# Moving the probability transpose of half the stick-breaking units of pairs 1 to 3 from the tensor engine to a 32×32 vector transpose plus a DRAM round trip, with a switched-off quarter-interleaved key layout and later forget-row loads

A Trainium2 kernel in Tile, reviewed for correctness before it was run.

## The reference

~~~python
import jax, jax.numpy as jnp
from jax import lax
import numpy as np
D_MODEL = 1024
BATCH = 1
SEQ = 1024
DEPTH = 1
CHUNK = 64
Q_BLOCK = 128
HEAD_DIM = 64
FOX_HEADS = 8
SB_HEADS = 8
FOX_WIDTH = FOX_HEADS * HEAD_DIM
SB_WIDTH = SB_HEADS * HEAD_DIM
MIX_WIDTH = FOX_WIDTH + SB_WIDTH
IN_SPLITS = (FOX_WIDTH, FOX_WIDTH, FOX_WIDTH, FOX_WIDTH, FOX_HEADS,
             SB_WIDTH, SB_WIDTH, SB_WIDTH, SB_WIDTH)
IN_WIDTH = 4 * FOX_WIDTH + FOX_HEADS + 4 * SB_WIDTH
DEEPNORM_ALPHA = (2.0 * DEPTH) ** 0.25
DEEPNORM_BETA = (8.0 * DEPTH) ** -0.25
LN_EPS = 1e-5
kernel_name = "hybrid_fox_stickbreaking_deepnorm_adaln"
def _layer_norm(x, gain=None, bias=None):
    xf = x.astype(jnp.float32)
    mu = jnp.mean(xf, axis=-1, keepdims=True)
    var = jnp.mean(jnp.square(xf - mu), axis=-1, keepdims=True)
    y = (xf - mu) * lax.rsqrt(var + LN_EPS)
    if gain is not None:
        y = y * gain.astype(jnp.float32) + bias.astype(jnp.float32)
    return y
def _split_columns(h):
    outs, off = [], 0
    for w in IN_SPLITS:
        outs.append(h[..., off:off + w])
        off += w
    return outs
def _to_heads(t, n_heads):
    b, s, _ = t.shape
    return t.reshape(b, s, n_heads, HEAD_DIM).transpose(0, 2, 1, 3)
def _from_heads(t):
    b, h, s, d = t.shape
    return t.transpose(0, 2, 1, 3).reshape(b, s, h * d)
def _fox_block(q, k, v, f_q, f_k, q_pos, k_pos):
    scale = HEAD_DIM ** -0.5
    s = jnp.einsum('bhqd,bhkd->bhqk', q, k).astype(jnp.float32) * scale
    s = s + (f_q[..., :, None] - f_k[..., None, :])
    causal = k_pos[None, :] <= q_pos[:, None]
    s = jnp.where(causal, s, -jnp.inf)
    p = jax.nn.softmax(s, axis=-1)
    return jnp.einsum('bhqk,bhkd->bhqd', p.astype(v.dtype), v)
def _stick_breaking_block(q, k, v, q_pos, k_pos):
    scale = HEAD_DIM ** -0.5
    z = jnp.einsum('bhqd,bhkd->bhqk', q, k).astype(jnp.float32) * scale
    strict = k_pos[None, :] < q_pos[:, None]
    log_beta = jax.nn.log_sigmoid(z)
    log_keep = jnp.where(strict, jax.nn.log_sigmoid(-z), 0.0)
    later = lax.cumsum(log_keep, axis=3, reverse=True) - log_keep
    w = jnp.where(strict, jnp.exp(log_beta + later), 0.0)
    return jnp.einsum('bhqk,bhkd->bhqd', w.astype(v.dtype), v)
def setup_inputs(seed: int = 0) -> dict:
    key = jax.random.key(seed)
    ks = jax.random.split(key, 16)
    x = jax.random.normal(ks[0], (BATCH, SEQ, D_MODEL), jnp.float32)
    c = jax.random.normal(ks[1], (BATCH, D_MODEL), jnp.float32)
    w_ada = jax.random.normal(ks[2], (DEPTH, D_MODEL, 3 * D_MODEL), jnp.float32) * (0.5 * D_MODEL ** -0.5)
    b_ada = 0.02 * jax.random.normal(ks[3], (DEPTH, 3 * D_MODEL), jnp.float32)
    col_scale = []
    for idx, w in enumerate(IN_SPLITS):
        is_value = idx in (2, 6)
        col_scale.append(jnp.full((w,), DEEPNORM_BETA if is_value else 1.0, jnp.float32))
    col_scale = jnp.concatenate(col_scale)
    w_in = jax.random.normal(ks[4], (DEPTH, D_MODEL, IN_WIDTH), jnp.float32) * (D_MODEL ** -0.5) * col_scale
    b_f = 2.0 + 0.5 * jax.random.normal(ks[5], (DEPTH, FOX_HEADS), jnp.float32)
    w_out = jax.random.normal(ks[6], (DEPTH, MIX_WIDTH, D_MODEL), jnp.float32) * (MIX_WIDTH ** -0.5) * DEEPNORM_BETA
    ln_g = 1.0 + 0.02 * jax.random.normal(ks[7], (DEPTH, D_MODEL), jnp.float32)
    ln_b = 0.02 * jax.random.normal(ks[8], (DEPTH, D_MODEL), jnp.float32)
    return {"x": x, "c": c, "w_ada": w_ada, "b_ada": b_ada, "w_in": w_in, "b_f": b_f,
            "w_out": w_out, "ln_g": ln_g, "ln_b": ln_b}
def reference(x, c, w_ada, b_ada, w_in, b_f, w_out, ln_g, ln_b):
    dtype = x.dtype
    seq = x.shape[1]
    n_blocks = seq // Q_BLOCK
    pos = jnp.arange(seq, dtype=jnp.int32)
    for layer in range(DEPTH):
        mod = jax.nn.silu(c) @ w_ada[layer] + b_ada[layer]
        shift = mod[:, :D_MODEL]
        scale = mod[:, D_MODEL:2 * D_MODEL]
        gate = mod[:, 2 * D_MODEL:]
        u = (_layer_norm(x) * (1.0 + scale[:, None, :].astype(jnp.float32))
             + shift[:, None, :].astype(jnp.float32)).astype(dtype)
        h = u @ w_in[layer]
        fq, fk, fv, fg, ff, sq, sk, sv, sg = _split_columns(h)
        log_f = jax.nn.log_sigmoid(ff.astype(jnp.float32) + b_f[layer].astype(jnp.float32))
        f_cum = jnp.cumsum(log_f, axis=1).transpose(0, 2, 1)
        fq, fk, fv = _to_heads(fq, FOX_HEADS), _to_heads(fk, FOX_HEADS), _to_heads(fv, FOX_HEADS)
        sq, sk, sv = _to_heads(sq, SB_HEADS), _to_heads(sk, SB_HEADS), _to_heads(sv, SB_HEADS)
        fox_out, sb_out = [], []
        for i in range(n_blocks):
            qs, ke = i * Q_BLOCK, (i + 1) * Q_BLOCK
            q_pos, k_pos = pos[qs:ke], pos[:ke]
            fox_out.append(_fox_block(fq[:, :, qs:ke], fk[:, :, :ke], fv[:, :, :ke],
                                      f_cum[:, :, qs:ke], f_cum[:, :, :ke], q_pos, k_pos))
            sb_out.append(_stick_breaking_block(sq[:, :, qs:ke], sk[:, :, :ke], sv[:, :, :ke],
                                                q_pos, k_pos))
        y_fox = _from_heads(jnp.concatenate(fox_out, axis=2)) * jax.nn.silu(fg)
        y_sb = _from_heads(jnp.concatenate(sb_out, axis=2)) * jax.nn.silu(sg)
        y = jnp.concatenate([y_fox, y_sb], axis=-1) @ w_out[layer]
        resid = DEEPNORM_ALPHA * x.astype(jnp.float32) + gate[:, None, :].astype(jnp.float32) * y.astype(jnp.float32)
        x = _layer_norm(resid, ln_g[layer], ln_b[layer]).astype(dtype)
    return x
_drawn_inputs = setup_inputs
def setup_inputs(seed=0):
    import zlib
    import numpy as np
    out = dict(_drawn_inputs(seed))
    spreads = {}
    factors = {'b_ada': 8.0, 'b_f': 64.0, 'ln_g': 8.19, 'ln_b': 8.56}
    for name, (base, spread) in spreads.items():
        noise = np.random.default_rng([zlib.crc32(name.encode()), seed]).standard_normal(out[name].shape)
        drawn = base * np.exp(spread * noise) if base else spread * noise
        out[name] = __import__('jax').numpy.asarray(drawn.astype(out[name].dtype))
    for name, factor in factors.items():
        out[name] = (out[name] * factor).astype(out[name].dtype)
    return out
~~~

## The kernel before

This version passed the check below.

Parts that the change does not touch are left out, as marked.

~~~python
from contextlib import ExitStack
import concourse.bass as bass
import concourse.tile as tile
from concourse import mybir
from concourse.masks import make_identity
from concourse._compat import with_exitstack
F32 = mybir.dt.float32
F32R = mybir.dt.float32r
AF = mybir.ActivationFunctionType
ALU = mybir.AluOpType
P = 128
SEQ = 1024
D = 1024
NB = 8
NPAIR = 8
HD = 64
EPS = 1e-5
ALPHA = 2.0 ** 0.25
SCALE = HD ** -0.5
MASKED = -1.0e30
BIG = 3.0e38
@with_exitstack
# ... lines 23 to 39 left out
):
    nc = tc.nc
    cp = ctx.enter_context(tc.tile_pool(name="const", bufs=1))
    sb = ctx.enter_context(tc.tile_pool(name="sb", bufs=1))
    ps = ctx.enter_context(tc.tile_pool(name="ps", bufs=1, space=bass.MemoryType.PSUM))
    dr = ctx.enter_context(tc.tile_pool(name="dr", bufs=1, space=bass.MemoryType.DRAM))
    def big(tag, bufs, name, dt=F32, shape=None):
        return sb.tile(shape or [P, 1024], dt, tag=tag, bufs=bufs, name=name)
    def att_tile(name, dt=F32):
        return big("att", 6, name, dt)
    def pt_tile(which, name, dt=F32R, shape=None):
        return big("pth" if which == 0 else "ptl", 3, name, dt, shape)
    def acc_tile(name):
        return ps.tile([P, 512], F32, tag="acc", bufs=2, name=name)
    def pv_tile(name, other=False):
        return ps.tile([P, 512], F32, tag="fl" if other else "pv", bufs=1, name=name)
    def t_tile(name):
        return ps.tile([P, 512], F32, tag="T", bufs=2, name=name)
    def s_tile(name):
        return ps.tile([P, 2, 512], F32, tag="S", bufs=1, name=name)
    RING = 5
    WARM = (1, 1, 0, 0, 0)
    NORM_ON = {6: nc.vector, 7: nc.vector}
    FROW = 12
    SPACE = 5
    GATE = 3
    CASTS_FIRST = (2, 7)
# ... lines 67 to 70 left out
        return stack
    ident = cp.tile([P, P], F32, tag="ident", name="ident")
    make_identity(nc, ident)
    causal = cp.tile([P, P], F32, tag="causal", name="causal")
    nc.gpsimd.memset(causal, 0.0)
    nc.gpsimd.affine_select(out=causal, in_=causal, pattern=[[-1, P]], base=0,
                            channel_multiplier=1, compare_op=ALU.is_ge, fill=MASKED)
    ones = cp.tile([P, 1], F32, tag="ones", name="ones")
    nc.gpsimd.memset(ones, 1.0)
    half = cp.tile([P, 1], F32R, tag="half", name="half")
    nc.gpsimd.memset(half.bitcast(F32), 0.5)
    qz = [[cp.tile([P, P], F32R, tag=f"qz{h}{b}", name=f"qz{h}{b}") for b in range(2)] for h in range(2)]
    for h in range(2):
        for t in qz[h]:
            nc.gpsimd.memset(t.bitcast(F32), 0.0)
    gate = cp.tile([P, D], F32, tag="gate", name="gate")
    mhalf = cp.tile([P, 1], F32, tag="mhalf", name="mhalf")
    nc.gpsimd.memset(mhalf, -0.5)
    y_dr = dr.tile([NPAIR, P, SEQ], F32, tag="y_dr", name="y_dr")
    wo_dr = dr.tile([2, NPAIR, P, D], F32, tag="wo_dr", name="wo_dr")
    f_dr = dr.tile([8, SEQ], F32, tag="f_dr", name="f_dr")
    def raw_tile(name):
        return sb.tile([P, 528], F32, tag="wraw", bufs=2, name=name)
    def ring_w(key):
        return [sb.tile([P, 528], F32R, tag=tag, bufs=RING, name=f"{tag}_{key}") for tag in ("whi", "wlo")]
    def fetch_w(key, src, n, scale=None, home=None):
        raw = raw_tile(f"raw_{key}")[:, :n]
        nc.sync.dma_start(raw, src)
        if scale is not None:
            nc.gpsimd.tensor_tensor(raw, raw, scale, op=ALU.mult)
        hi, lo = home or ring_w(key)
        nc.gpsimd.tensor_scalar(hi[:, :n], raw, 1.0, 1.0, op0=ALU.mult, op1=ALU.mult)
        nc.gpsimd.tensor_tensor(lo[:, :n], raw, hi.bitcast(F32)[:, :n], op=ALU.subtract)
        return hi, lo
    def fetch_half(p, m, h):
        return fetch_w(f"{p}_{m}_{h}", w_qkg[p, m, h], 512)
    def fetch_m(p, m):
        return [fetch_half(p, m, h) for h in range(2)]
    E = mybir.EngineType
    start_order = tc.manual_schedule(engines={E.PE, E.SP})
    start_order.__enter__()
    c_sb = cp.tile([P, NB], F32, tag="c_sb", name="c_sb")
    nc.scalar.dma_start(c_sb, c_t)
    xt, wss_sb = [], []
    def load_x(t):
        xi = att_tile(f"x_{t}") if t < 6 else pt_tile(0, f"x_{t}", F32)
        nc.sync.dma_start(xi, x[t * P:(t + 1) * P, :])
        xt.append(xi)
    def load_ss(kb):
        t = sb.tile([P, 2, D], F32, tag="v", bufs=3, name=f"wss_{kb}")
        for a in ((0, 1), (1, 2)):
            nc.sync.dma_start(t[:, a[0]:a[1], :], w_ss[kb, :, a[0]:a[1], :])
        wss_sb.append(t)
    bss_sb = cp.tile([P, NB, 2], F32, tag="bss", name="bss_sb")
    cm = cp.tile([P, NB], F32, tag="cm", name="cm")
    sc = cp.tile([P, NB], F32, tag="sc", name="sc")
    nc.scalar.activation(cm, c_sb, AF.Sigmoid)
    nc.gpsimd.tensor_tensor(sc, cm, c_sb, op=ALU.mult)
    sc_all = s_tile("sc_all")
    for kt in range(NB):
        nc.tensor.matmul(sc_all[:, kt // 4, kt % 4 * P:][:, :P], sc[:, kt:kt + 1].to_broadcast([P, P]), ident,
                         start=True, stop=True)
    powed, joined = [None], {}
    def ln_finish(st, name, with_eps=False):
        mv = sb.tile([P, 2], F32, tag="mv", bufs=3, name=f"mv_{name}")
        joined["last"] = nc.vector.bn_aggr(mv, st)
        rs = sb.tile([P, 2], F32, tag="rs", bufs=3, name=f"rs_{name}")
        var = mv[:, 1:2]
        if not with_eps:
            var = rs[:, 0:1]
            nc.gpsimd.tensor_scalar_add(var, mv[:, 1:2], EPS)
        powed[0] = nc.gpsimd.tensor_tensor(rs[:, 0:1], var, mhalf, op=ALU.pow)
        return mv, rs
    def ln_stats(src, name):
        st = sb.tile([P, 3, 6], F32, tag="st", bufs=3, name=f"st_{name}")[:, :2, :]
        nc.vector.bn_stats(st[:, 0, :], src[:, 0:512])
        nc.vector.bn_stats(st[:, 1, :], src[:, 512:1024])
        return ln_finish(st, name)
    u_hi = [big(f"u{kb}", 1, f"uh_{kb}", F32R) for kb in range(NB)]
    u_lo = [big(f"v{kb}", 1, f"ul_{kb}", F32R) for kb in range(NB)]
    modc = cp.tile([P, NB, 2], F32, tag="modc", name="modc")
    norm = {}
    def norm_stats(t):
        mv, rs = norm[t] = ln_stats(xt[t], f"a{t}")
        joined[t] = joined.pop("last")
        if t not in NORM_ON:
            nc.gpsimd.tensor_scalar(rs[:, 1:2], mv[:, 0:1], rs[:, 0:1], -1.0, op0=ALU.mult, op1=ALU.mult)
    def norm_x(t, a=0, b=D):
        mv, rs = norm[t]
        xs = xt[t][:, a:b]
        if t in NORM_ON:
            return NORM_ON[t].tensor_scalar(xs, xs, mv[:, 0:1], rs[:, 0:1], op0=ALU.subtract, op1=ALU.mult)
        return nc.scalar.activation(xs, xs, AF.Identity, scale=rs[:, 0:1], bias=rs[:, 1:2])
    def mod_term(kb, i):
        w = wss_sb[kb][:, i, :].rearrange("p (a b) -> p a b", a=2)
        return nc.vector.tensor_tensor_reduce(out=w, in0=sc_all, in1=w, op0=ALU.mult, op1=ALU.add, scale=1.0,
                                              scalar=bss_sb[:, kb, i:i + 1], accum_out=modc[:, kb, i:i + 1])
    xT = {}
    def u_turn(kb, a=0, b=512, tp=None, tiles=None):
        tp = xT[kb, a] = tp or t_tile(f"xT_{kb}_{a}")
        for t in tiles or range(a // P, b // P):
            nc.tensor.transpose(tp[:, t * P - a:t * P - a + P], xt[t][:, kb * P:(kb + 1) * P], ident)
    def u_high(kb, a=0, b=512):
        return nc.scalar.activation(u_hi[kb][:, a:b], xT[kb, a][:, :b - a], AF.Identity,
                                    scale=modc[:, kb, 0:1], bias=modc[:, kb, 1:2])
    def u_full(kb, a=0, b=512):
        full = xT[kb, a][:, :b - a]
        return nc.scalar.activation(full, full, AF.Identity, scale=modc[:, kb, 0:1], bias=modc[:, kb, 1:2])
    def u_round(kb, a=0, b=512):
        u_high(kb, a, b)
        return u_full(kb, a, b)
    def u_rest(kb, a=0, b=512):
        return nc.vector.tensor_tensor(u_lo[kb][:, a:b], xT.pop((kb, a))[:, :b - a],
                                       u_hi[kb].bitcast(F32)[:, a:b], op=ALU.subtract)
    def evac_q(p, ch, acc, qst, heads):
        s = slice(ch * 512, ch * 512 + 512)
        for h in heads:
            r = slice(h * HD, h * HD + HD)
            o = slice((1 - h) * HD, (1 - h) * HD + HD)
            nc.scalar.activation(qst[h][r, s], acc[r, :], AF.Copy, scale=SCALE)
            nc.vector.scalar_tensor_tensor(qst[h][o, s], acc[r, :], SCALE, qst[h].bitcast(F32)[r, s],
                                           op0=ALU.mult, op1=ALU.subtract)
    def evac_k(p, ch, acc, kst, klo, heads):
        s = slice(ch * 512, ch * 512 + 512)
        for h in heads:
            r = slice(h * HD, h * HD + HD)
            o = slice((1 - h) * HD, (1 - h) * HD + HD)
            first = nc.scalar.copy(kst[h][r, s], acc[r, :])
            kf = kst[h].bitcast(F32)
            nc.sync.dma_start(kf[o, s], kf[r, s])
            if p not in CASTS_FIRST:
                last = nc.vector.tensor_tensor(klo[r, s], acc[r, :], kf[r, s], op=ALU.subtract)
        if p in CASTS_FIRST:
            for h in heads:
                r = slice(h * HD, h * HD + HD)
                last = nc.vector.tensor_tensor(klo[r, s], acc[r, :], kst[h].bitcast(F32)[r, s], op=ALU.subtract)
        return first, last
    def evac_g(p, ch, acc, sg):
        s = slice(ch * 512, ch * 512 + 512)
        nc.scalar.activation(sg[:, s], acc, AF.Tanh, scale=0.5)
        nc.vector.scalar_tensor_tensor(sg[:, s], sg[:, s], 1.0, acc, op0=ALU.add, op1=ALU.mult)
    def m_step(acc, tiles, kt, ch):
        hi, lo = tiles[kt // 4]
        c = slice((kt % 4) * P, (kt % 4) * P + P)
        s = slice(ch * 512, ch * 512 + 512)
        nc.tensor.matmul(acc, hi[:, c], u_hi[kt][:, s], start=(kt == 0), stop=False)
        nc.tensor.matmul(acc, hi[:, c], u_lo[kt][:, s], start=False, stop=False)
        nc.tensor.matmul(acc, lo[:, c], u_hi[kt][:, s], start=False, stop=(kt == NB - 1))
    qst, kst, klo, sgt, vt = {}, {}, {}, {}, {}
    def make_q(p):
        qst[p] = [big("q", 4, f"q_{p}_{h}", F32R) for h in range(2)]
    def make_k(p):
        kst[p] = [big("k", 4, f"k_{p}_{h}", F32R) for h in range(2)]
        klo[p] = big("kl", 2, f"kl_{p}", F32R)
    def make_g(p):
        sgt[p] = big("sg", 2, f"sg_{p}")
    def evac_m(p, m, ch, acc, heads=(0, 1)):
        if m == 0:
            evac_q(p, ch, acc, qst[p], heads)
        elif m == 1:
            return evac_k(p, ch, acc, kst[p], klo[p], heads)
        else:
            evac_g(p, ch, acc, sgt[p])
    def gen_m(p, m):
        tiles = fetch_m(p, m)
        yield
        (make_q, make_k, make_g)[m](p)
        for ch in ((1, 0) if m == 2 and p >= 4 else (0, 1)):
            acc = acc_tile(f"m_{p}_{m}_{ch}")
            for kt in range(NB):
                m_step(acc, tiles, kt, ch)
                if kt == NB - 1:
                    evac_m(p, m, ch, acc)
                if kt % 2 == 1:
                    yield
    fsb = cp.tile([P, 8, NB], F32, tag="fsb", name="fsb")
    flf = cp.tile([P, 1 + 8 * NB], F32, tag="flf", name="flf")
    nc.gpsimd.memset(flf[:, 0:1], 0.0)
    later = cp.tile([P, 8, NB], F32, tag="later", name="later")
    nc.gpsimd.memset(later, 1.0)
    nc.gpsimd.memset(later[:, :, 0:1], 0.0)
    def make_v(g):
        for p in (2 * g, 2 * g + 1):
            vt[p] = sb.tile([P, NB, 256], F32R, tag="v", bufs=3, name=f"v_{p}")
    v_last = []
    def v_tile(g, t, acc, quarters):
        n = 264 if g == 1 else 256
        ts_ = slice(t * P, (t + 1) * P)
        for kt in range(NB):
            hi, lo = quarters[kt // 2]
            s = slice((kt % 2) * n, (kt % 2) * n + n)
            nc.tensor.matmul(acc[:, :n], u_hi[kt][:, ts_], hi[:, s], start=(kt == 0), stop=False)
            nc.tensor.matmul(acc[:, :n], u_lo[kt][:, ts_], hi[:, s], start=False, stop=False)
            nc.tensor.matmul(acc[:, :n], u_hi[kt][:, ts_], lo[:, s], start=False, stop=(kt == NB - 1))
            if kt == 3:
                yield
        for i in range(2):
            v4 = vt[2 * g + i].rearrange("p t (x c) -> p t x c", c=HD)
            a4 = acc[:, i * P:(i + 1) * P].rearrange("p (x c) -> p x c", c=HD)
            v_last[:] = [nc.scalar.copy(v4[:, t, 0::2, :], a4),
                         nc.vector.tensor_tensor(v4[:, t, 1::2, :], a4, v4.bitcast(F32)[:, t, 0::2, :],
                                                 op=ALU.subtract)]
        if g == 1:
            nc.vector.tensor_tensor(fsb[:, :, t], acc[:, 256:264], bf_sb, op=ALU.add)
        yield
    def gen_v(g, quarters=None, tiles=range(NB)):
        n = 264 if g == 1 else 256
        if quarters is None:
            quarters = []
            for h in range(4):
                src = w_vf[h] if g == 1 else w_v[g - (g > 1), h]
                quarters.append(fetch_w(f"v{g}_{h}", src, 2 * n))
        yield
        if g:
            make_v(g)
        for t in tiles:
            yield from v_tile(g, t, acc_tile(f"v_{g}_{t}"), quarters)
    def forget_logs():
        ff = fsb.rearrange("p h t -> p (h t)")
        ab = cp.tile([P, 64], F32, tag="fab", name="fab")
# ... lines 291 to 293 left out
        nc.scalar.activation(ab, ab, AF.Ln)
        nc.gpsimd.tensor_scalar(ff, ff, 0.0, 1.0, op0=ALU.min, op1=ALU.mult)
        nc.gpsimd.tensor_tensor(lf, ff, ab, op=ALU.add)
        return lf
    def forget_rows(lf):
        scratch = att_tile("fscratch")
        tri, fr = scratch[:, :P], scratch[:64, P:2 * P]
        nc.gpsimd.memset(tri, 1.0)
        nc.gpsimd.affine_select(out=tri, in_=tri, pattern=[[1, P]], base=0,
                                channel_multiplier=-1, compare_op=ALU.is_ge, fill=0.0)
        fp = t_tile("fcum")
        nc.tensor.matmul(fp[:, 64:129], ones.to_broadcast([P, P]), flf, start=True, stop=True)
        nc.tensor.matmul(fp[:, :64], tri, lf, start=True, stop=True)
        pre = fsb.rearrange("p h t -> p (h t)")
        nc.vector.tensor_tensor_scan(pre, fp[:, 64:128], later.rearrange("p h t -> p (h t)"), initial=0.0,
                                     op0=ALU.add, op1=ALU.mult)
        fc = cp.tile([P, 64], F32, tag="fab", name="fc")
        nc.vector.scalar_tensor_tensor(fc, fp[:, :64], -1.0, pre, op0=ALU.mult, op1=ALU.subtract)
        yield
        ft = t_tile("frow")[:64, :P]
        nc.tensor.transpose(ft, fc, ident)
        nc.scalar.copy(fr, ft)
        nc.sync.dma_start(f_dr.rearrange("h (t p) -> (h t) p", p=P), fr)
        yield
    fb = {}
    def load_fb(hh):
        fb[hh] = att_tile(f"fb_{hh}")
        nc.scalar.dma_start(fb[hh], f_dr[hh:hh + 1, :].to_broadcast([P, SEQ]))
    st_w, st_pt = {}, {}
    floor, ps_causal = [], []
    zq = {}
    turn = [0, 0]
    def att_query(u):
        p, h, i = u
        zq[u] = z = qz[h][turn[h] % 2]
        turn[h] += 1
        r = slice(h * HD, h * HD + HD)
        nc.scalar.copy(z[r, :], qst[p][h].bitcast(F32)[r, i * P:i * P + P])
    def att_causal(u):
        p, h, i = u
        if p >= 4:
            f = fb[2 * (p - 4) + h]
            dg = slice(i * P, i * P + P)
            nc.vector.tensor_tensor(f[:, dg], f[:, dg], ps_causal[0][:, :P] if ps_causal else causal, op=ALU.add)
    def att_scores(u, following):
        p, h, i = u
        z = zq.pop(u)
        ke = (i + 1) * P
        ns = 1 if ke <= 512 else 2
        w = ke // ns
        qs = slice(i * P, i * P + P)
        dg = slice(ke - P, ke)
        if p >= 4:
            f = fb[2 * (p - 4) + h]
        S = s_tile(f"S_{p}_{h}_{i}")
        for s in range(ns):
            ks = slice(s * w, s * w + w)
            nc.tensor.matmul(S[:, s, :w], qst[p][h][:, qs], kst[p][h][:, ks], start=True, stop=False)
            nc.tensor.matmul(S[:, s, :w], z, klo[p][:, ks], start=False, stop=True)
        v3 = lambda a: a[:, :ke].rearrange("p (a b) -> p a b", a=ns)
        if p >= 4:
            a = att_tile(f"a_{p}_{h}_{i}")
            nm = sb.tile([P, 1], F32, tag="nm", bufs=4, name=f"nm_{p}_{h}_{i}")
            l = sb.tile([P, 1], F32, tag="l", bufs=4, name=f"l_{p}_{h}_{i}")
            rows = nc.vector.tensor_tensor_reduce(out=v3(a), in0=S[:, :ns, :w], in1=v3(f),
                                           op0=ALU.add, op1=ALU.min, scale=-1.0, scalar=BIG,
                                           accum_out=nm)
            if following:
                with after(rows):
                    att_causal(following)
            nc.scalar.activation(a[:, :ke], a[:, :ke], AF.Exp, scale=-1.0, bias=nm, accum_out=l)
            nc.vector.reciprocal(l, l)
            nc.gpsimd.tensor_scalar(a[:, :ke], a[:, :ke], l, 1.0, op0=ALU.mult, op1=ALU.mult)
            st_w[u] = a
        else:
            kp = att_tile(f"kp_{p}_{h}_{i}")
            be = att_tile(f"be_{p}_{h}_{i}")
            nc.scalar.activation(v3(kp), S[:, :ns, :w], AF.Sigmoid, scale=-1.0)
            nc.scalar.activation(v3(be), S[:, :ns, :w], AF.Sigmoid)
            n = min(ke, 512)
            rv = kp[:, ke - n:ke][:, ::-1]
            scan = nc.vector.tensor_tensor_scan(rv, rv, floor[0][:, 512 - n:][:, ::-1], initial=0.0,
                                                op0=ALU.mult, op1=ALU.max)
            if ke > n:
                rv = kp[:, :ke - n][:, ::-1]
                scan = nc.vector.tensor_tensor_scan(rv, rv, floor[0][:, 0:1].to_broadcast([P, ke - n]),
                                                    initial=kp[:, ke - n:ke - n + 1], op0=ALU.mult, op1=ALU.max)
            with after(scan):
                att_causal(following)
            nc.gpsimd.tensor_tensor(be[:, :ke - 1], be[:, :ke - 1], kp[:, 1:ke], op=ALU.mult)
            nc.gpsimd.memset(be[:, ke - 1:ke], 0.0)
            st_w[u] = be
    def att_transpose(u):
        p, h, i = u
        a = st_w.pop(u)
        j, qo = i // 2, (i % 2) * P
        for g in range((i // 4) + 1):
            n = min(4, i + 1 - 4 * g)
            if (p, h, j, g) not in st_pt:
                st_pt[p, h, j, g] = [pt_tile(x, f"pt{x}_{p}_{h}_{j}_{g}", F32R, [P, 4, 256])
                                     for x in range(2)]
            hi, lo = st_pt[p, h, j, g]
            tp = t_tile(f"T_{p}_{h}_{i}_{g}")
            for b in range(n):
                kb = 4 * g + b
                nc.tensor.transpose(tp[:, b * P:(b + 1) * P], a[:, kb * P:(kb + 1) * P], ident)
            t3 = tp[:, :n * P].rearrange("p (a b) -> p a b", a=n)
            nc.scalar.copy(hi[:, :n, qo:qo + P], t3)
            nc.vector.tensor_tensor(lo[:, :n, qo:qo + P], t3, hi.bitcast(F32)[:, :n, qo:qo + P],
                                    op=ALU.subtract)
    y_last = []
    def att_pv(p, h, j):
        acc = pv_tile(f"pv_{p}_{h}_{j}")
        last = 2 * j + 1
        def product(part, kb, m=P, start=False, stop=False):
            pt = st_pt[p, h, j, kb // 4][part]
            q0 = P if kb == last else 0
            nc.tensor.matmul(acc[:m, q0:256], vt[p][:, kb, h * P:h * P + m], pt[:, kb % 4, q0:],
                             start=start, stop=stop)
        for kb in range(max(1, last - 1)):
            product(0, kb, start=kb == 0)
        product(0, last)
        for kb in range(last - 1):
            product(1, kb, HD)
        product(1, last, HD)
        if j:
            product(1, last - 1, HD)
        product(0 if j else 1, last - 1, stop=True)
        r = slice(h * HD, h * HD + HD)
        o = slice((1 - h) * HD, (1 - h) * HD + HD)
        qs = slice(j * 256, j * 256 + 256)
        ty = sb.tile([P, 512], F32, tag="ty", bufs=2, name=f"ty_{p}_{h}_{j}")
        tm, yt = ty[:, :256], ty[:, 256:]
        nc.scalar.copy(tm[r, :], acc[o, :256])
        nc.vector.tensor_tensor(yt[r, :], acc[r, :256], tm[r, :], op=ALU.add)
        nc.gpsimd.tensor_tensor(yt[r, :], yt[r, :], sgt[p][r, qs], op=ALU.mult)
        if p == NPAIR - 1:
            if not y_last:
                y_last.extend([big("sg", 2, "y7h", F32R), big("kl", 2, "y7l", F32R)])
            yh, yl = y_last
            nc.scalar.copy(yh[r, qs], yt[r, :])
            nc.gpsimd.tensor_tensor(yl[r, qs], yt[r, :], yh.bitcast(F32)[r, qs], op=ALU.subtract)
        else:
            nc.sync.dma_start(y_dr[p, r, qs], yt[r, :])
    def chain(gens):
        for g in gens:
# ... lines 440 to 446 left out
    START = ((0, 0), (0, 1), (0, 2), (1, 0), (1, 1))
    NW = 4
    xt_early = t_tile("xT_early")
    acc0 = [t_tile("st_q0"), acc_tile("st_k0"), acc_tile("st_g0"), pv_tile("st_q1"), pv_tile("st_k1", True)]
    raw_w, split, split_at, used = {}, {}, {}, [0]
    raws = []
# ... lines 453 to 458 left out
    def load_w4(kb, n=1):
        raw = start_raw(n).rearrange("p (m c) -> p m c", m=NW)
        src = w_qkg.rearrange("p m h k c -> (p m) h k c")[0:NW, kb // 4, :, kb % 4 * P:(kb % 4 + n) * P]
        nc.sync.dma_start(raw, src.rearrange("m k c -> k m c"))
        for d in range(n):
            raw_w["k", kb + d] = raw[:, :, d * P:(d + 1) * P]
    def load_w1(h):
        raw = start_raw(1)
        nc.sync.dma_start(raw, w_qkg[START[NW][0], START[NW][1], h])
        raw_w["h", h] = raw.rearrange("p (m c) -> p m c", m=4)
    def start_split(key):
        n = len(split)
        if n < RING:
            hi, lo = ring_w(f"st{n}")
        else:
            home = (pt_tile(1, f"hw_{n}") if n < RING + 3 else pt_tile(0, f"hw_{n}") if n == RING + 3
                    else big("sg", 2, f"hw_{n}", F32R))
            hi, lo = home[:, :512], home[:, 512:]
        split[key] = hi, lo
        h3, l3 = (t[:, :512].rearrange("p (m c) -> p m c", m=4) for t in (hi, lo))
        first = nc.gpsimd.tensor_scalar(h3, raw_w[key], 1.0, 1.0, op0=ALU.mult, op1=ALU.mult) if key == ("k", 0) \
            else nc.scalar.copy(h3, raw_w[key])
        split_at[key] = (first,
                         nc.gpsimd.tensor_tensor(l3, raw_w[key], h3.bitcast(F32), op=ALU.subtract))
    def start_steps(ns, accs, kb, a=0, b=512, parts=(0, 1)):
        s = slice(a, b)
        w = {}
        for n in ns:
            hi, lo = split[("k", kb) if n < NW else ("h", kb // 4)]
            at = n if n < NW else kb % 4
            w[n] = hi[:, at * P:at * P + P], lo[:, at * P:at * P + P]
        if 0 in parts:
            turns = [(n, x) for n in ns for x in range(2)] if kb else [(n, x) for x in range(2) for n in ns]
            for n, x in turns:
                nc.tensor.matmul(accs[n], w[n][x], u_hi[kb][:, s], start=(kb == 0 and x == 0), stop=False)
        if 1 in parts:
            for n in ns:
                nc.tensor.matmul(accs[n], w[n][0], u_lo[kb][:, s], start=False, stop=(kb == NB - 1))
    def busy(n):
        for _ in range(n):
            nc.tensor.matmul(acc0[NW].rearrange("p (a b) -> p a b", a=4), ident,
                             ident.rearrange("p (a b) -> p a b", a=1).to_broadcast([P, 4, P]),
                             start=True, stop=True)
    nc.scalar.dma_start(bss_sb, b_ss)
    for t in range(4):
# ... lines 504 to 519 left out
    FIRST = 256
# ... lines 521 to 524 left out
    for t in range(4):
        u_turn(0, tp=xt_early, tiles=(t,))
        busy(WARM[1 + t])
    start_split(("k", 0))
# ... lines 529 to 541 left out
    ALL = range(NW + 1)
    v0_w, v0_raw = {}, {}
    spare = big("sg", 2, "v0_w2", F32R)
    v0_home = {2: (spare[:, :512], spare[:, 512:]),
               3: [sb.tile([P, 512], F32R, tag="ty", bufs=2, name=f"v0_w3_{x}") for x in range(2)]}
    def v0_load(n):
        if n == 0:
            home = sb.tile([P, 4, 512], F32R, tag="v", bufs=3, name="v0_home")
# ... lines 550 to 679 left out
    for n in range(5):
# ... lines 681 to 684 left out
        if n == 2:
            floor.append(ps.tile([P, 512], F32, tag="fl", bufs=1, name="floor"))
            nc.vector.memset(floor[0][:, :512 - P], 0.0)
            nc.scalar.copy(floor[0][:, 512 - P:], ident)
    bf_sb = cp.tile([P, 8], F32, tag="bf", name="bf_sb")
# ... lines 690 to 715 left out
    def load_ln():
        lgb[0] = sb.tile([P, 2, D], F32, tag="v", bufs=3, name="lngb")
# ... lines 718 to 728 left out
    def load_y(t):
        ts_ = slice(t * P, (t + 1) * P)
        for p0, n in ((0, 4), (4, 3)):
# ... lines 732 to 735 left out
            nc.gpsimd.tensor_scalar(hi[:, :n * P], raw, 1.0, 1.0, op0=ALU.mult, op1=ALU.mult)
            nc.gpsimd.tensor_tensor(lo[:, :n * P], raw, hi.bitcast(F32)[:, :n * P], op=ALU.subtract)
    o_acc = {}
    OUT_ORDER = (6, 7, 4, 5, 2, 3, 0, 1)
    def groups(t):
        return ((0, 512), (512, 768), (768, 1024)) if t == OUT_ORDER[-1] else ((0, 512), (512, 1024))
    def o_step(t, h, pr):
        if pr == 0:
            o_acc[t, h] = acc_tile(f"o_{t}_{h}")
        acc = o_acc[t, h]
        if pr == NPAIR - 1:
            yh, yl = (v[:, t * P:(t + 1) * P] for v in y_last)
        else:
            yh, yl = (v[:, pr % 4 * P:][:, :P] for v in y_t[t, pr // 4])
        hi, lo = wo[pr]
        s = slice(*groups(t)[h])
        acc = acc[:, :s.stop - s.start]
        nc.tensor.matmul(acc, yh, hi[:, s], start=(pr == 0), stop=False)
        nc.tensor.matmul(acc, yl, hi[:, s], start=False, stop=False)
        nc.tensor.matmul(acc, yh, lo[:, s], start=False, stop=(pr == NPAIR - 1))
    res = {}
    def o_half(t, h):
        ts_ = slice(t * P, (t + 1) * P)
        s = slice(*groups(t)[h])
        ng = len(groups(t))
        if h == 0:
            xr = big("k", 4, f"xr_{t}")
            nc.sync.dma_start(xr, x[ts_, :])
            res[t] = (att_tile(f"r_{t}"), xr, sb.tile([P, 3, 6], F32, tag="st", bufs=3, name=f"st_b{t}")[:, :ng, :])
        r, xr, st = res[t]
        nc.vector.scalar_tensor_tensor(r[:, s], xr[:, s], ALPHA, o_acc[t, h][:, :s.stop - s.start],
                                       op0=ALU.mult, op1=ALU.add)
        nc.vector.bn_stats(st[:, h, :], r[:, s])
        final = t == OUT_ORDER[-1]
        if final and h == 0:
            nc.gpsimd.tensor_scalar_add(st[:, 0, 2:3], st[:, 0, 2:3], EPS * D)
        if h == ng - 1:
            mv, rs = ln_finish(st, f"b{t}", with_eps=final)
            cuts = ((0, 512), (512, 832)) if t == OUT_ORDER[-1] else ((0, 512), (512, 1024))
            for a, b in cuts:
                gain, bias = ((ps_ln[i][a // 512][:, :b - a] for i in range(2)) if ps_ln else
                              (lgb[0][:, i, a:b] for i in range(2)))
                nc.vector.scalar_tensor_tensor(r[:, a:b], r[:, a:b], mv[:, 0:1], gain,
                                               op0=ALU.subtract, op1=ALU.mult)
                nc.vector.scalar_tensor_tensor(r[:, a:b], r[:, a:b], rs[:, 0:1], bias,
                                               op0=ALU.mult, op1=ALU.add)
                nc.sync.dma_start(out[ts_, a:b], r[:, a:b])
            if t == OUT_ORDER[-1]:
                e = slice(832, 1024)
                nc.gpsimd.tensor_scalar(rs[:, 1:2], mv[:, 0:1], rs[:, 0:1], -1.0, op0=ALU.mult, op1=ALU.mult)
                nc.scalar.activation(r[:, e], r[:, e], AF.Identity, scale=rs[:, 0:1], bias=rs[:, 1:2])
                nc.gpsimd.tensor_tensor(r[:, e], r[:, e], lgb[0][:, 0, e], op=ALU.mult)
                nc.vector.tensor_tensor(r[:, e], r[:, e], ps_ln[1][1][:, 832 - 512:], op=ALU.add)
                nc.sync.dma_start(out[ts_, e], r[:, e])
    def gen_out_first(t):
        for h in range(2):
            for pr in range(NPAIR - 1):
                o_step(t, h, pr)
                yield
    def gen_out_last(t):
        for h in range(2):
            o_step(t, h, NPAIR - 1)
            o_half(t, h)
            yield
    def gen_out(t):
        for h in range(len(groups(t))):
            for pr in range(NPAIR):
                o_step(t, h, pr)
                if pr == NPAIR - 1:
                    o_half(t, h)
                yield
    def gen_last_g(p):
        tiles = fetch_m(p, 2)
        yield
        make_g(p)
        accs = [acc_tile(f"m_{p}_2_{ch}") for ch in range(2)]
        for kt in range(NB):
            for ch in (1, 0):
                m_step(accs[ch], tiles, kt, ch)
            if kt == NB - 1:
                for ch in (1, 0):
                    evac_m(p, 2, ch, accs[ch])
            load_wo(kt)
            yield
# ... lines 820 to 829 left out
    FILL = (18, 36, 34, 34, 36, 36, 29, 8)
    LEAD = 2
    LAG = 2
    W0 = 100.0
    OUT0 = 4
    TAIL = (2, 2, 2, 2, 2, 2, 4, 4, 4, 4, 8)
    G7 = 6
    YLOAD = (6, 9, 12, 14, 16)
# ... lines 838 to 842 left out
    def order(p):
        if p < 4:
            return [(p, h, i) for h in range(2) for i in range(NB)]
        if p < NPAIR - 1:
            return [(p, h, i) for h in range(2) for i in reversed(range(NB))]
        return [(p, h, i + d) for i in reversed(range(0, NB, 2)) for h in range(2) for d in (1, 0)]
    units = [u for p in range(NPAIR) for u in order(p)]
    want = [0.0]
    for p in range(NPAIR):
        size = [W0 + u[2] + 1 for u in order(p)]
        if p == NPAIR - 1:
            size = [1] * G7 + [0] * (16 - G7)
        for w in size:
            for _ in range(2):
                want.append(want[-1] + FILL[p] * w / (2 * sum(size)))
    want += [want[-1]] * 16
    seen = set()
    ready = []
    LAST = 16 * (NPAIR - 1)
    tail = chain([gen_out_first(6), gen_out_last(6)] + [gen_out(t) for t in OUT_ORDER[1:]])
    for k in range(len(units) + LAG + 1):
        if k < len(units):
            if k == 16 * 4 - 1:
                load_fb(0)
                load_fb(1)
            if k == 0:
                att_query(units[0])
            with after(*last_evac if k == 0 else ()):
                att_scores(units[k], units[k + 1] if k + 1 < len(units) else None)
            if k == 16 * 4 - 1:
                ps_causal.append(ps.tile([P, 512], F32, tag="fl", bufs=1, name="ps_causal"))
                nc.scalar.copy(ps_causal[0][:, :P], causal)
            if k + 1 < len(units):
                att_query(units[k + 1])
            p, h, i = units[k]
            if 4 <= p < NPAIR - 1 and i == 0:
                load_fb(2 * (p - 4) + h + 2)
        fill(want[2 * k + LEAD + 1])
        while ready:
            att_pv(*ready.pop(0))
        if LAG <= k < len(units) + LAG:
            u = units[k - LAG]
            att_transpose(u)
            seen.add(u)
            if (u[0], u[1], u[2] ^ 1) in seen:
                ready.append((u[0], u[1], u[2] // 2))
        fill(want[2 * k + LEAD + 2])
        if k >= LAST + OUT0:
            for _ in range(TAIL[min(k - LAST - OUT0, len(TAIL) - 1)]):
                next(tail, None)
        if k == LAST:
            load_y(6)
            load_ln()
        for i, d in enumerate(YLOAD):
            if k == LAST + d:
                load_y(OUT_ORDER[i + 1])
    for t in OUT_ORDER[1 + len(YLOAD):]:
        load_y(t)
    ln_to_psum()
    for _ in tail:
        pass
    pe_order.__exit__(None, None, None)
_OUTS = [((1024, 1024), 'float32')]
def _layout(i):
    import numpy as np
    w_ada, b_ada, w_in, w_out = (np.asarray(i[k])[0] for k in ('w_ada', 'b_ada', 'w_in', 'w_out'))
# ... lines 909 to 933 left out
def kernel(**inputs):
# ... lines 935 to 938 left out
    from concourse.bass_utils import run_bass_kernel_spmd as _run
    nc = _bacc.Bacc("TRN2", target_bir_lowering=False, num_devices=1, dynamic_dma_scratch_size=2048)
    arrays, args = {}, []
    for name, v in _layout(inputs).items():
        a = _np.ascontiguousarray(v)
        arrays[f"in_{name}_dram"] = a
        args.append(nc.dram_tensor(f"in_{name}_dram", a.shape, _mybir.dt.from_np(a.dtype), kind="ExternalInput").ap())
    for i, (shape, dtype) in enumerate(_OUTS):
        dt = _mybir.dt.from_np(_np.dtype(dtype))
        args.append(nc.dram_tensor(f"out_{i}_dram", shape, dt, kind="ExternalOutput").ap())
    with _tile.TileContext(nc, schedule_with_timeline_sim=True) as tc:
        tile_hybrid_layer(tc, *args)
    r = _run(nc, [arrays], core_ids=[0])
    return r.results[0]["out_0_dram"].reshape(1, 1024, 1024)
~~~

## The change

The change takes transposes off the tensor engine for even query blocks of pairs 1 to 3. The vector engine transposes 32×32 blocks of the weights, and DMAs through a DRAM tile `far` move the blocks to their partitions, so that the tile returns with keys on partitions. `att_transpose` then only splits it into high and low parts, and it is deferred to the odd partner's turn to give the DMAs time. A second, quarter-interleaved key layout is written in behind `quartered(p)`, which returns False, and the `load_fb` calls are moved to the first unit of the following head.

~~~diff
--- before.py
+++ after.py
@@ -88,8 +88,15 @@
     nc.gpsimd.memset(mhalf, -0.5)
     y_dr = dr.tile([NPAIR, P, SEQ], F32, tag="y_dr", name="y_dr")
     wo_dr = dr.tile([2, NPAIR, P, D], F32, tag="wo_dr", name="wo_dr")
     f_dr = dr.tile([8, SEQ], F32, tag="f_dr", name="f_dr")
+    def by_blocks(t, n, natural):
+        return t[:, :n * P].rearrange("p (k s c) -> p k s c" if natural else "p (s k c) -> p k s c", k=n, s=4)
+    def on_dma(u):
+        p, h, i = u
+        return 0 < p < 4 and i % 2 == 0
+    def quartered(p):
+        return False
     def raw_tile(name):
         return sb.tile([P, 528], F32, tag="wraw", bufs=2, name=name)
     def ring_w(key):
         return [sb.tile([P, 528], F32R, tag=tag, bufs=RING, name=f"{tag}_{key}") for tag in ("whi", "wlo")]
@@ -191,20 +198,31 @@
             nc.vector.scalar_tensor_tensor(qst[h][o, s], acc[r, :], SCALE, qst[h].bitcast(F32)[r, s],
                                            op0=ALU.mult, op1=ALU.subtract)
     def evac_k(p, ch, acc, kst, klo, heads):
         s = slice(ch * 512, ch * 512 + 512)
+        def made(t, r):
+            return t[r, :].rearrange("p (k s c) -> p k s c", k=4, s=4) if quartered(p) else t[r, :]
+        def home(t, r):
+            if not quartered(p):
+                return t[r, s]
+            return t[r, :].rearrange("p (s k c) -> p k s c", s=4, c=32)[:, 4 * ch:4 * ch + 4]
         for h in heads:
             r = slice(h * HD, h * HD + HD)
             o = slice((1 - h) * HD, (1 - h) * HD + HD)
-            first = nc.scalar.copy(kst[h][r, s], acc[r, :])
             kf = kst[h].bitcast(F32)
-            nc.sync.dma_start(kf[o, s], kf[r, s])
+            first = nc.scalar.copy(home(kst[h], r), made(acc, r))
+            if quartered(p):
+                both = [kf[x, :].rearrange("p (s z) -> p s z", s=4)[:, :, ch * P:ch * P + P] for x in (o, r)]
+                nc.sync.dma_start(*both)
+            else:
+                nc.sync.dma_start(kf[o, s], kf[r, s])
             if p not in CASTS_FIRST:
-                last = nc.vector.tensor_tensor(klo[r, s], acc[r, :], kf[r, s], op=ALU.subtract)
+                last = nc.vector.tensor_tensor(home(klo, r), made(acc, r), home(kf, r), op=ALU.subtract)
         if p in CASTS_FIRST:
             for h in heads:
                 r = slice(h * HD, h * HD + HD)
-                last = nc.vector.tensor_tensor(klo[r, s], acc[r, :], kst[h].bitcast(F32)[r, s], op=ALU.subtract)
+                last = nc.vector.tensor_tensor(home(klo, r), made(acc, r), home(kst[h].bitcast(F32), r),
+                                               op=ALU.subtract)
         return first, last
     def evac_g(p, ch, acc, sg):
         s = slice(ch * 512, ch * 512 + 512)
         nc.scalar.activation(sg[:, s], acc, AF.Tanh, scale=0.5)
@@ -312,9 +330,14 @@
         yield
         ft = t_tile("frow")[:64, :P]
         nc.tensor.transpose(ft, fc, ident)
         nc.scalar.copy(fr, ft)
-        nc.sync.dma_start(f_dr.rearrange("h (t p) -> (h t) p", p=P), fr)
+        if quartered(4):
+            for hh in range(8):
+                nc.sync.dma_start(f_dr[hh].rearrange("(s t c) -> t s c", s=4, c=32),
+                                  fr[8 * hh:8 * hh + 8, :].rearrange("t (s c) -> t s c", s=4))
+        else:
+            nc.sync.dma_start(f_dr.rearrange("h (t p) -> (h t) p", p=P), fr)
         yield
     fb = {}
     def load_fb(hh):
         fb[hh] = att_tile(f"fb_{hh}")
@@ -333,38 +356,62 @@
         p, h, i = u
         if p >= 4:
             f = fb[2 * (p - 4) + h]
             dg = slice(i * P, i * P + P)
-            nc.vector.tensor_tensor(f[:, dg], f[:, dg], ps_causal[0][:, :P] if ps_causal else causal, op=ALU.add)
+            tri = ps_causal[0][:, :P] if ps_causal else causal
+            fd = f[:, dg]
+            if quartered(p):
+                fd = f.rearrange("p (s k c) -> p k s c", s=4, c=32)[:, i]
+                tri = tri.rearrange("p (s c) -> p s c", s=4)
+            nc.vector.tensor_tensor(fd, fd, tri, op=ALU.add)
     def att_scores(u, following):
         p, h, i = u
         z = zq.pop(u)
         ke = (i + 1) * P
         ns = 1 if ke <= 512 else 2
         w = ke // ns
+        moved = on_dma(u)
+        quarters = quartered(p)
+        run = (i + 1) * 32
         qs = slice(i * P, i * P + P)
         dg = slice(ke - P, ke)
         if p >= 4:
             f = fb[2 * (p - 4) + h]
         S = s_tile(f"S_{p}_{h}_{i}")
+        by_quarter = lambda t: t.rearrange("p (s z) -> p s z", s=4)
+        if quarters:
+            S4 = by_quarter(S.rearrange("p a b -> p (a b)") if ns == 2 else S[:, 0, :])[:, :, :run]
         for s in range(ns):
             ks = slice(s * w, s * w + w)
-            nc.tensor.matmul(S[:, s, :w], qst[p][h][:, qs], kst[p][h][:, ks], start=True, stop=False)
-            nc.tensor.matmul(S[:, s, :w], z, klo[p][:, ks], start=False, stop=True)
+            sp, kh, kl = S[:, s, :w], kst[p][h][:, ks], klo[p][:, ks]
+            if quarters:
+                some = slice(4 * s // ns, 4 * (s + 1) // ns)
+                sp, kh, kl = S4[:, some], *(by_quarter(t)[:, some, :run] for t in (kst[p][h], klo[p]))
+            nc.tensor.matmul(sp, qst[p][h][:, qs], kh, start=True, stop=False)
+            nc.tensor.matmul(sp, z, kl, start=False, stop=True)
         v3 = lambda a: a[:, :ke].rearrange("p (a b) -> p a b", a=ns)
         if p >= 4:
             a = att_tile(f"a_{p}_{h}_{i}")
             nm = sb.tile([P, 1], F32, tag="nm", bufs=4, name=f"nm_{p}_{h}_{i}")
             l = sb.tile([P, 1], F32, tag="l", bufs=4, name=f"l_{p}_{h}_{i}")
-            rows = nc.vector.tensor_tensor_reduce(out=v3(a), in0=S[:, :ns, :w], in1=v3(f),
+            ends = v3(a), S[:, :ns, :w], v3(f)
+            if quarters:
+                ends = by_quarter(a[:, :ke]), S4, by_quarter(f)[:, :, :run]
+            rows = nc.vector.tensor_tensor_reduce(out=ends[0], in0=ends[1], in1=ends[2],
                                            op0=ALU.add, op1=ALU.min, scale=-1.0, scalar=BIG,
                                            accum_out=nm)
             if following:
                 with after(rows):
                     att_causal(following)
             nc.scalar.activation(a[:, :ke], a[:, :ke], AF.Exp, scale=-1.0, bias=nm, accum_out=l)
             nc.vector.reciprocal(l, l)
-            nc.gpsimd.tensor_scalar(a[:, :ke], a[:, :ke], l, 1.0, op0=ALU.mult, op1=ALU.mult)
+            if moved:
+                nc.scalar.activation(a[:, :ke], a[:, :ke], AF.Copy, scale=l)
+                squares = att_tile(f"sq_{p}_{h}_{i}")
+                nc.vector.transpose(by_blocks(squares, i + 1, False), by_blocks(a, i + 1, True))
+                through_dram(u, squares, a)
+            else:
+                nc.gpsimd.tensor_scalar(a[:, :ke], a[:, :ke], l, 1.0, op0=ALU.mult, op1=ALU.mult)
             st_w[u] = a
         else:
             kp = att_tile(f"kp_{p}_{h}_{i}")
             be = att_tile(f"be_{p}_{h}_{i}")
@@ -381,9 +428,20 @@
             with after(scan):
                 att_causal(following)
             nc.gpsimd.tensor_tensor(be[:, :ke - 1], be[:, :ke - 1], kp[:, 1:ke], op=ALU.mult)
             nc.gpsimd.memset(be[:, ke - 1:ke], 0.0)
+            if moved:
+                nc.vector.transpose(by_blocks(kp, i + 1, False), by_blocks(be, i + 1, True))
+                through_dram(u, kp, be)
             st_w[u] = be
+    def through_dram(u, src, dst):
+        p, h, i = u
+        ke, run = (i + 1) * P, (i + 1) * 32
+        far = dr.tile([P, SEQ], F32, tag="far", bufs=4, name=f"far_{p}_{h}_{i}")
+        nc.sync.dma_start(far[:, :ke], src[:, :ke])
+        for s in range(4):
+            nc.sync.dma_start(dst[s * 32:s * 32 + 32, :ke].rearrange("k (q r) -> k q r", q=4),
+                              far[:, s * run:s * run + run].rearrange("(q k) r -> k q r", q=4))
     def att_transpose(u):
         p, h, i = u
         a = st_w.pop(u)
         j, qo = i // 2, (i % 2) * P
@@ -392,12 +450,23 @@
             if (p, h, j, g) not in st_pt:
                 st_pt[p, h, j, g] = [pt_tile(x, f"pt{x}_{p}_{h}_{j}_{g}", F32R, [P, 4, 256])
                                      for x in range(2)]
             hi, lo = st_pt[p, h, j, g]
+            if on_dma(u):
+                full = a[:, :(i + 1) * P].rearrange("p (q k c) -> p k q c", q=4, c=32)[:, 4 * g:4 * g + n]
+                parts = [t[:, :n, qo:qo + P].rearrange("p k (q c) -> p k q c", q=4)
+                         for t in (hi, hi.bitcast(F32), lo)]
+                nc.scalar.copy(parts[0], full)
+                eng = nc.gpsimd if p >= 4 or g else nc.vector
+                eng.tensor_tensor(parts[2], full, parts[1], op=ALU.subtract)
+                continue
             tp = t_tile(f"T_{p}_{h}_{i}_{g}")
             for b in range(n):
                 kb = 4 * g + b
-                nc.tensor.transpose(tp[:, b * P:(b + 1) * P], a[:, kb * P:(kb + 1) * P], ident)
+                block = a[:, kb * P:(kb + 1) * P]
+                if quartered(p):
+                    block = a[:, :(i + 1) * P].rearrange("p (s k c) -> p s k c", s=4, c=32)[:, :, kb]
+                nc.tensor.transpose(tp[:, b * P:(b + 1) * P], block, ident)
             t3 = tp[:, :n * P].rearrange("p (a b) -> p a b", a=n)
             nc.scalar.copy(hi[:, :n, qo:qo + P], t3)
             nc.vector.tensor_tensor(lo[:, :n, qo:qo + P], t3, hi.bitcast(F32)[:, :n, qo:qo + P],
                                     op=ALU.subtract)
@@ -874,18 +943,22 @@
                 nc.scalar.copy(ps_causal[0][:, :P], causal)
             if k + 1 < len(units):
                 att_query(units[k + 1])
             p, h, i = units[k]
-            if 4 <= p < NPAIR - 1 and i == 0:
-                load_fb(2 * (p - 4) + h + 2)
+            if k > 64 and i == NB - 1 and units[k - 1][2] == 0 and 2 * (p - 4) + h + 1 < 8:
+                load_fb(2 * (p - 4) + h + 1)
         fill(want[2 * k + LEAD + 1])
         while ready:
             att_pv(*ready.pop(0))
         if LAG <= k < len(units) + LAG:
             u = units[k - LAG]
-            att_transpose(u)
+            other = (u[0], u[1], u[2] ^ 1)
+            if not on_dma(u):
+                att_transpose(u)
+                if on_dma(other):
+                    att_transpose(other)
             seen.add(u)
-            if (u[0], u[1], u[2] ^ 1) in seen:
+            if other in seen:
                 ready.append((u[0], u[1], u[2] // 2))
         fill(want[2 * k + LEAD + 2])
         if k >= LAST + OUT0:
             for _ in range(TAIL[min(k - LAST - OUT0, len(TAIL) - 1)]):
~~~

## The check

The check is the build for the chip, then a run in the instruction-level simulator with its race detector on. The run must end, and the outputs must be finite and agree with the reference within bounds. The ways it can end:

A. it passes
B. a data race: two accesses to the same memory (SBUF, PSUM or DRAM) that nothing orders, a PSUM bank conflict among them
C. a semaphore race: a wait that different increments can meet, or an increment or clear that is not ordered with a wait and can change what the wait sees
D. deadlock or hang: instructions wait on each other for ever, whether the build finds the cycle, the simulator stops, or the run times out
E. NaN or inf turns up in an output or on the way
F. wrong values: finite, but they differ from the reference by more than the check allows
G. a read of memory that was never written or still holds another tile's data, or an access out of bounds
H. the build refuses the kernel: no space, an operand or instruction that the hardware rules do not allow, or a check of the builder such as low-precision accumulation
I. the chip stops the program with an error

## The review, before the run

**Layout of the moved path.** `by_blocks(be, n, True)` reads column k·128+s·32+r. The output view writes column s·run+k·32+c, with run = 32(i+1). A blockwise 32×32 transpose gives kp[32q+r, s·run+k·32+c] = be[32q+c, k·128+s·32+r].

`through_dram` then sets dst[32s+r, q·run+x] = far[32q+r, s·run+x]. With x = k·32+c, partition 32s+r is the key within block k and 32q+c is the query.

`att_transpose` reads `"p (q k c) -> p k q c"` and writes `hi[:, :n, qo:qo+P]` viewed as `(q c)`. This is the same [key, block, query] that the tensor-engine path left there. i=0 (run 32) and i=6 (run 224) both work out, and every far column read is below ke. The moves are fp32 copies, so numerics are unchanged.

**Order around kp, be and far.** GpSimd's product and the `memset` of the last column come before the vector transpose, which overwrites `kp` after its last reader. The far write follows the transpose. The four reads follow the far write and overwrite `be` after the transpose has read it. All are tracked tile accesses, as `y_dr` and `f_dr` already are. `far` is made anew for each moved unit.

**Deferred turn.** Pairs 1 to 3 run i upward. An even unit is only added to `seen`. Its odd partner calls `att_transpose(u)`, then `att_transpose(other)`, and then makes the pair ready. `st_w` is popped once per unit.

i and i^1 give the same j and group count, so the tiles are shared, with columns 0:128 and 128:256 disjoint. The unwritten part, block `last` at columns 0:128, is skipped by `q0 = P if kb == last`.

**Slots of "att" (6).** On an odd unit k the live tiles are be(k-3), be(k-2), be(k-1), perhaps kp(k-1) still in DMA, kp(k) and be(k), which makes exactly six. `fscratch` makes a seventh, but kp(k-1) is freed by DMA alone, so the tensor engine's fixed order is not involved.

The tightest point is k=63. There be60, be61, be62, kp62, fb0 and fb1 fill all six slots. kp63 takes the slot of kp62 after its far write. be63 waits for be60 or be61, which are released by iteration 63's `att_transpose` calls.

Those transposes come after S(63)'s matmuls in tensor order. The matmuls need only S(62) drained, and nothing up to the transposes needs be63. S(64) comes later still. `ps_causal` waits for the scan of unit 63, which needs kp63 only. No cycle is found. At k=65 the count is be62, be63, fb0, fb1, a64, a65, which fits.

**Slots of "pth"/"ptl" (3).** The pair's tiles are now created at the odd turn, later than before, while `att_pv` keeps its place. Pressure is lower.

**Forget rows.** fb0 and fb1 load at k=63. The new condition fires at k = 72, 80, 88, 96, 104 and 112 and loads fb 2 to 7. First use is by `att_causal` one unit ahead. fb2 is needed at k=79, and fb7, the closest, at k=113 after its load at k=112. In pair 7 the condition fires only at its first unit, since `units[113]` has i=6. At most two fb tiles are live, as before.

**Switched-off code.** With `quartered` False, `evac_k`, `att_scores`, `att_causal` and the `f_dr` write reduce to the former operands. `S4` is never touched. The `moved` branch for p≥4 never runs.

**Operand rules.** The new views have at most three free dimensions. GpSimd reads SBUF only, and its fp32r low part matches `fetch_w`. The vector transpose in 32×32 SBUF blocks is what the Trainium skill's VectorE page describes. Each DMA steps SBUF partitions in dim 0 only; the `(q k)` split is on the DRAM side, as the skill's DMA page requires. No new SBUF or PSUM tag appears.

**Least trusted.** `nc.vector.transpose` on fp32 with a strided four-dimensional output comes first: the builder must accept it and the simulator must stream it block by block. The slots at k=63 come second.

A 84%, B 2%, C 1%, D 4%, E 1%, F 3%, G 1%, H 4%, I 0%
Forecast: A

## The result

The version passed the check. It also gave the right result on a Trainium2 chip.

## Which parts matter

Each of these was run through the same check:

- the change without its part at lines 198 to 316 (from `first = nc.scalar.copy(kst[h][r, s], acc[r, :])`) of the kernel before: passed the check
- the change without its part at lines 349 to 366 (from `for s in range(ns):`) of the kernel before: passed the check

## Why

**What is live.** `quartered(p)` returns False and `on_dma` is true only for pairs 1 to 3 with even i. The key layout in `evac_k`, the `f_dr` split and the p ≥ 4 `moved` branch therefore never take their new arm. Two runs agree with this. The check passed without the part at lines 198 to 316, and without the part at lines 349 to 366. Neither run touches the live moved path of pairs 1 to 3.

**Layout.** The vector transpose reads `be` as blocks (k s c) and writes `kp` as (s k c). This gives kp[32q+r, s·run+32k+c] = be[32q+c, 128k+32s+r], with run = 32(i+1).

`far[:, s * run:s * run + run].rearrange("(q k) r -> k q r", q=4)` then lands in partitions 32s to 32s+31 at column q·run. Partition 32s+r holds the key and (q, c) the query. `att_transpose` reads exactly that with `"p (q k c) -> p k q c"`.

Swapping q and k in the DRAM view would keep every shape and give finite wrong weights (not run). Starting each slice at s·256, with its length still run, would take the last slice of `far` past column ke, into columns never written for that tile (not run).

**Order.** The vector transpose overwrites `kp` after GpSimd's product has read it. It reads `be` after `nc.gpsimd.memset(be[:, ke - 1:ke], 0.0)`. The write of `far` depends on the transpose, and each of the four reads depends on that write. The reads refill `be` only after the transpose has read it. These are tile accesses, so the framework derives the waits.

**Deferred turn.** An even unit of pairs 1 to 3 is only added to `seen`. Its odd partner runs both `att_transpose` calls before `ready.append`. Both calls share j and the group tiles, in columns 0:128 and 128:256. Block `last` at columns 0:128 stays unwritten and is skipped by `q0 = P if kb == last else 0`. Without that offset, `att_pv` would read bytes never written for that tile (not run).

**Slots of "att".** At k = 63 be60, be61, be62, kp62, fb0 and fb1 fill the six slots. kp63 follows the release of kp62 by its write to `far`. be63 follows be60 or be61.

Unit 61 is transposed on the tensor engine after S(63) and before S(64). Unit 60 never uses the tensor engine in `att_transpose`; ScalarE, VectorE and GpSimd release it. No wait points back to be63. If the tensor work of unit 61 came after S(64), S(64) would wait for S(63) to drain, and that for be63's slot (not run).

**Forget rows.** The loads fire at k = 72, 80, 88, 96, 104 and 112 for rows 2 to 7. Row 2 is first needed at k = 79 and row 7 at k = 113. Keeping the old `+ 2` at the new place would load row 3 at k = 72 and leave `fb[2]` missing (not run).

**Not settled.** No run takes out the moved path alone. No run tests fewer slots of "att", and none turns `quartered` on, so that layout is unproven. Nothing shown says whether the change is faster.

## On a chip

The version also gave the right result on a Trainium2 chip, so the fp32 vector transpose with a strided output and the DRAM round trip are confirmed there for that run. A simulator pass alone leaves DMA timing open: the Trainium skill's page "DMA: Bandwidth & Descriptors" states that the same queue does not order a dependent DMA and only the full completion semaphore does, and from the code that order between the write and the reads of `far` rests on derived waits. Run-to-run variation and speed on the chip rest on nothing shown.

## The review in hindsight

The forecast was right. Two steps decided it. The first composed the vector transpose and the DRAM views into one index map, ending at "the same [key, block, query] that the tensor-engine path left there". The second counted the "att" slots at k = 63 and followed each waiter to its release.

There is one small flaw. The review says of be60 and be61, "Those transposes come after S(63)'s matmuls in tensor order." Unit 60 is (3, 1, 4), so `on_dma` holds and the branch ends in `continue` before any `nc.tensor.transpose`. Its release depends on the DMAs, two ScalarE copies and two subtractions into the group tiles, not on a tensor transpose of its own. The conclusion stands, since the release of be61 alone would serve be63.

The place it trusted least, the fp32 `nc.vector.transpose` with a strided output, was accepted by the build and gave right values in the simulator and on the chip.

## What to carry to other kernels

When a block transpose is split into a 32×32 vector transpose and a DMA move, write both as one index map and compare it with the view the consumer reads, for the smallest and the largest block count. Keep the partition step in dim 0 of the SBUF side and put the block split on the DRAM side. When a consumer is deferred, recount the slots of the shared tag at the busiest trip and name the engine that releases each one. Code behind a switch that is off gets no proof from a pass: here the check passed with two such parts taken out.
